# A change to a kernel

A Trainium2 kernel in Tile. Each change is traced through the code before it is run; then its result is given, and at the end why.

## The inputs

From the reference program:

~~~python
D_MODEL = 1024
BATCH = 1
SEQ = 256
DEPTH = 2
A_HEADS = 4
A_KEY_DIM = 128
A_VAL_DIM = 128
A_KEY_WIDTH = A_HEADS * A_KEY_DIM
A_WIDTH = A_HEADS * A_VAL_DIM
HGRN_CHUNK = 64
B_WIDTH = D_MODEL - A_WIDTH
B_BLOCKS = 8
B_BLOCK_DIM = B_WIDTH // B_BLOCKS
B_CONV = 4
RG_C = 8.0
C_HEADS = 16
C_HEAD_DIM = D_MODEL // C_HEADS
Q_BLOCK = 128
D_FF = 2816
FFN_CONV = 3
EPS = 1e-6
N_EVEN = (DEPTH + 1) // 2
N_ODD = DEPTH // 2
EVEN_SIZES = (A_KEY_WIDTH, A_KEY_WIDTH, A_WIDTH, A_WIDTH, B_WIDTH, B_WIDTH)
EVEN_IN = sum(EVEN_SIZES)
ODD_SIZES = (D_MODEL, D_MODEL, D_MODEL, C_HEADS)
ODD_IN = sum(ODD_SIZES)
N_MIXERS = 2
N_EVEN_2 = (DEPTH + 1) // 2
N_ODD_2 = DEPTH // 2
MLA_HEADS = 16
QK_NOPE = 64
QK_ROPE = 32
V_DIM = 64
Q_LORA = 384
KV_LORA = 256
MLA_IN = Q_LORA + KV_LORA + QK_ROPE
ROPE_THETA = 10000.0
NEG_INF = -1e30
S5_GROUP = 16
S5_GROUPS = D_MODEL // S5_GROUP
S5_STATE = 64
DT_MIN = 0.001
DT_MAX = 0.1
N_EXPERTS = 8
TOP_K = 2
D_FF_EXPERT = 3584
def setup_inputs(seed=0):
    out = dict(first_inputs(seed))
    for name, value in second_inputs(seed + 1).items():
        if name != "x":
            out[name + "_2"] = value
    return out
def setup_inputs(seed=0):
    import zlib
    import numpy as np
    out = dict(_drawn_inputs(seed))
    spreads = {}
    factors = {'hgrn_lb_logits': 4.924,
     'rg_ba': 8.0,
     'rg_bx': 8.0,
     'ffn_conv_b': 3.364,
     'mix_norm_2': 2.893,
     'mla_q_norm_2': 8.0,
     'mla_kv_norm_2': 5.224,
     's5_lambda_re_2': 64.0,
     's5_lambda_im_2': 26.824,
     's5_log_dt_2': 39.2,
     's5_b_re_2': 59.384,
     's5_b_im_2': 50.248,
     's5_c_re_2': 29.936,
     's5_c_im_2': 51.24,
     'ffn_norm_2': 3.825}
    for name, (base, spread) in spreads.items():
        noise = np.random.default_rng([zlib.crc32(name.encode()), seed]).standard_normal(out[name].shape)
        drawn = base * np.exp(spread * noise) if base else spread * noise
        out[name] = __import__('jax').numpy.asarray(drawn.astype(out[name].dtype))
    for name, factor in factors.items():
        out[name] = (out[name] * factor).astype(out[name].dtype)
    return out
~~~

## The kernel

This version passes the check below. Parts that the changes do not touch are left out, as marked.

~~~python
import math
from contextlib import ExitStack
import numpy as np
import concourse.bass as bass
import concourse.bacc as _bacc
import concourse.tile as tile
from concourse import mybir
from concourse.bass_utils import run_bass_kernel_spmd
F32 = mybir.dt.float32
F32R = mybir.dt.float32r
BF16 = mybir.dt.bfloat16
I32 = mybir.dt.int32
# ... lines 13 to 17 left out
P = 128
T = 256
D = 1024
KC = D // P
# ... lines 22 to 29 left out
SN = T // SL
HALF = P // 2
# ... lines 32 to 51 left out
        self.parts, self.at, self.n = [], {}, 0
# ... lines 53 to 55 left out
        self.at[name] = (self.n, a.shape[1])
# ... lines 57 to 60 left out
def _kpc(w, c):
    k, n = w.shape
    return np.ascontiguousarray(w.reshape(k // P, P, n // c, c).transpose(2, 1, 0, 3))
# ... lines 64 to 76 left out
def layout(I):
# ... lines 78 to 96 left out
    pk.add("foxb", fb)
# ... lines 98 to 133 left out
    o["w_ev"] = _kpc(np.concatenate(order, axis=1), 256)
# ... lines 135 to 139 left out
    w = I["odd_w_in"][0]
    o["w_oqk"] = _pairs(w[:, :1024], w[:, 1024:2048])
    o["w_ov"] = _kpc(w[:, 2048:3072], 256)
    o["w_of"] = _kpc(w[:, 3072:], 16)[0]
    o["w_oo"] = _rows(I["odd_w_out"][0], 2)
    w = I["mla_w_in_2"][0]
    o["w_mi"] = _kpc(w[:, :512], 256)
    o["w_mi2"] = _kpc(w[:, 512:], 160)[0]
    w = I["mla_w_uq_2"][0].reshape(384, 16, 96)
    w = np.concatenate(
        [w[:, :, 64:80].reshape(384, 256), w[:, :, 80:].reshape(384, 256), w[:, :, :64].reshape(384, 1024)], axis=1
    )
    o["w_uqr"] = _kpc(w[:, :512], 512)[0]
    o["w_uqn"] = _kpc(w[:, 512:], 256)
    w = I["mla_w_ukv_2"][0].reshape(256, 16, 2, 64).transpose(0, 2, 1, 3).reshape(256, 2048)
    o["w_uk"] = _kpc(w[:, :1024], 256)
    o["w_uv"] = _kpc(w[:, 1024:], 512)
# ... lines 157 to 159 left out
    o["w_s5"] = _kpc(I["s5_w_in_2"][0], 256)
# ... lines 161 to 184 left out
        self.tiles, self.per = tiles, per
# ... lines 186 to 190 left out
class Normed:
    def __init__(self, net, gain):
        self.gain, self.rb, self.early = gain, None, 3
# ... lines 194 to 200 left out
class Net:
    def __init__(self, ctx, tc, i, out, pk_at, cst_at, dbg):
# ... lines 203 to 205 left out
        pool = lambda name, bufs, **k: ctx.enter_context(tc.tile_pool(name=name, bufs=bufs, **k))
# ... lines 207 to 212 left out
        self.whi = pool("whi", 4)
        self.wlo = pool("wlo", 4)
        self.ps_acc = pool("ps_acc", 4, space=PSUM)
        self.ps_g = pool("ps_g", 2, space=PSUM)
# ... lines 217 to 227 left out
        self.before = self.cp.tile([P, P], BF16, name="before")
# ... lines 229 to 251 left out
    def g(self, name, c=None):
        a, n = self.pk_at[name]
        return self.pkt[:, a : a + n] if c is None else self.pkt[:, a + c : a + c + 1]
    def nm(self, s):
        self.n += 1
        return "%s_%d" % (s, self.n)
    def tl(self, pool, tag, shape, dt=F32, bufs=None):
        return pool.tile(shape, dt, tag=tag, name=self.nm(tag), bufs=bufs)
    def dump(self, name, ap):
# ... lines 261 to 267 stand in the diff
        n = int(np.prod(shape[1:]))
        if raw is None:
            if self.lent and self.turn_no == len(self.raws) - 1:
                pool, tag, bufs = self.lent.pop(0)
            else:
                self.turn_no += 1
                pool, tag, bufs = self.raws[self.turn_no % len(self.raws)], "raw", None
            raw = self.tl(pool, tag, [P, n], bufs=bufs)
            flat = view
            if len(shape) == 3:
                flat = view.rearrange("p a b -> p (a b)")
            elif len(shape) == 4:
                flat = view.rearrange("p a b c -> p (a b c)")
            nc.sync.dma_start(raw, flat)
        pieces = min(d for d in range(1, shape[1] + 1) if shape[1] % d == 0 and n // d <= 1024)
        his, los = [], []
        m, per = n // pieces, shape[1] // pieces
        for q in range(pieces):
            src = raw[:, q * m : (q + 1) * m]
            if q in whole:
                his.append(src.rearrange("p (a b) -> p a b", a=per))
                los.append(None)
                continue
            hi = self.tl(self.whi, "hi", [P, m], F32R)
            lo = self.tl(self.wlo, "lo", [P, m], F32R)
            with ExitStack() as held:
                if self.hold:
                    for ins in self.hold.pop(0):
                        held.enter_context(self.tc.issue_after(ins))
                self.last_lo = self.split(hi, lo, src)
            for out, t in ((his, hi), (los, lo)):
                if len(shape) == 4:
                    t = t.rearrange("p (a b c) -> p a b c", a=per, b=shape[2])
                else:
                    t = t.rearrange("p (a b) -> p a b", a=per)
                out.append(t)
        return _Pieces(his, per), _Pieces(los, per)
    def mm3(self, out, a, b, start, stop):
        (ah, al), (bh, bl) = a, b
        self.mm(out, ah, bh, start, False)
        self.mm(out, ah, bl, False, False)
        self.mm(out, al, bh, False, stop)
    def fm_tile(self, w, x, ms, kc=KC, ps=None):
        if ps is None:
            ps = self.tl(self.ps_g, "g", [P, len(ms), T])
        for n, m in enumerate(ms):
            for k in range(kc):
                self.mm3(
                    ps[:, n, :],
                    (m(w[0], k), m(w[1], k)),
                    (x[0][:, k, :], x[1][:, k, :]),
                    k == 0,
                    k == kc - 1,
                )
        return ps
    def fm_tiles(self, ws, x, ms):
        pss = [self.tl(self.ps_g, "g", [P, len(ms), T]) for _ in ws]
        for k in range(KC):
            for w, ps in zip(ws, pss):
                for n, m in enumerate(ms):
                    self.mm3(
# ... lines 329 to 332 left out
                        k == KC - 1 and n == len(ms) - 1,
                    )
        return pss
    def split(self, hi, lo, src):
        self.last_hi = self.nc.scalar.activation(hi, src, AF.Copy)
# ... lines 338 to 341 left out
        hi = self.tl(pool, "xh", [P, n, T], F32R, bufs=1)
# ... lines 343 to 359 left out
    def rstd(self, sums, warm=False):
# ... lines 361 to 366 left out
        self.normed = [first.ins, last.ins]
# ... lines 368 to 370 left out
        self.nc.scalar.activation(d, after, AF.Abs_reciprocal_sqrt, bias=self.eps, scale=0.0)
    def column(self, row, pool=None):
        ps = self.tl(self.ps_m, "m", [P, 2])
# ... lines 374 to 378 left out
    def wide(self, row, n, rows=P):
        return row[:rows].rearrange("p (o t) -> p o t", o=1).to_broadcast([rows, n, T])
# ... lines 381 to 391 left out
    def order(self, inst, before):
        self.tc.add_manual_dep(
            inst.ins,
            before.ins.name,
# ... lines 396 to 398 left out
    def feed_split(self, h, c):
        nc = self.nc
        x = self.x[:, c, :]
        hi = nc.scalar.activation(h.hi[:, c, :], x, AF.Copy, scale=self.g(h.gain, c))
# ... lines 403 to 405 left out
        nc.vector.scalar_tensor_tensor(
            h.lo[:, c, :], x, self.g(h.gain, c), h.hi[:, c, :].bitcast(F32), op0=ALU.mult, op1=ALU.subtract
        )
    def feed_sum(self, h, c):
# ... lines 410 to 413 left out
        if c == KC - 1:
            h.rb = self.rstd(h.sums)
# ... lines 416 to 419 left out
    def postnorm_add(self, acc, gain, nxt):
        with self.tc.tile_pool(name="pn", bufs=4, reuse_waits="tile") as pn, self.tc.high_priority():
            return self.postnorm_add_(pn, acc, gain, nxt)
    def postnorm_add_(self, pn, acc, gain, nxt):
# ... lines 424 to 438 left out
        rb = self.rstd(sums, True)
# ... lines 440 to 466 left out
    def even_consts(self):
# ... lines 468 to 472 left out
        z, s, s2, sp = (self.tl(tmp, n, [P, 4]) for n in ("spz", "sps", "sp2", "sp"))
# ... lines 474 to 496 left out
    def even_mix(self, ev):
# ... lines 498 to 528 left out
        ps = [fm(0)]
# ... lines 530 to 540 left out
        after = self.tc.issue_after
        for t in range(2):
            qs = q_t[:, 2 * t : 2 * t + 2, :]
            late = normed(2 + t, qs)
# ... lines 545 to 549 left out
        nc.vector.tensor_copy(self.before, self.c("before"))
# ... lines 551 to 562 left out
        nc.scalar.activation(b, b, AF.Exp, scale=-1.0)
# ... lines 564 to 596 left out
        for hp in range(2):
            ps = self.tl(self.ps_acc, "acc", [P, 2, 2, P])
            for j in range(2):
                hd = 2 * hp + j
                for tt in range(2):
                    sl = slice(tt * P, (tt + 1) * P)
# ... lines 603 to 628 left out
        on = big([P, 2, 4, P])
# ... lines 630 to 673 left out
        oa = big()
# ... lines 675 to 708 left out
    def log1p(self, out, z, s, s2):
        nc = self.nc
        nc.vector.tensor_scalar(s, z, 2.0, None, op0=ALU.add)
        nc.vector.reciprocal(s, s)
        nc.vector.tensor_tensor(s, s, z, op=ALU.mult)
        nc.vector.tensor_tensor(s2, s, s, op=ALU.mult)
        nc.vector.tensor_scalar(out, s2, 2.0 / 15.0, 2.0 / 13.0, op0=ALU.mult, op1=ALU.add)
        for k in (11, 9, 7, 5, 3, 1):
            nc.vector.tensor_tensor(out, out, s2, op=ALU.mult)
            nc.vector.tensor_scalar(out, out, 2.0 / k, None, op0=ALU.add)
        nc.vector.tensor_tensor(out, out, s, op=ALU.mult)
    def ffn(self, h, w_up, w_down, act, side={}):
        i = self.i
        with self.tc.tile_pool(name="ff", bufs=2, reuse_waits="tile") as ff:
            early = self.tl(self.ps_acc, "acc", [P, 2, T]) if h.early > 3 else None
            acc = self.acc_banks()
            held = {}
# ... lines 726 to 728 left out
            ms = [lambda t, k, m=m: t[:, k, m, :] for m in range(2)]
# ... lines 730 to 733 left out
            for j in range(NFF):
                ps = pss.pop(0) if pss else self.fm_tile(self.weights(i[w_up][j]), h, ms)
# ... lines 736 to 741 left out
                held[j] = (ah, al)
                if j in side:
                    with self.tc.issue_after(last.ins):
# ... lines 745 to 749 left out
    def conv_ffn(self, l, h, nxt, side={}):
        nc = self.nc
        def act(ff, j, ps):
            hr = self.tl(ff, "hr", [P, 2, T])
            nc.vector.tensor_tensor(hr, ps, self.wide(h.rb, 2), op=ALU.mult)
# ... lines 755 to 775 left out
    def swiglu(self, h, nxt, side={}):
        nc = self.nc
        def act(ff, j, ps):
            hr = self.tl(ff, "hr", [P, 2, T])
            nc.vector.tensor_tensor(hr, ps, self.wide(h.rb, 2), op=ALU.mult)
# ... lines 781 to 786 left out
    def plain_add(self, acc, nxt):
        with self.tc.high_priority():
# ... lines 789 to 796 left out
    def attend_probs(self, ap, qa, ka, kd, hd, f):
        nc = self.nc
        sc = self.tl(self.ps_acc, "acc", [P, 384])
        q, k = qa[:kd, hd, :], ka[:kd, hd, :]
# ... lines 801 to 814 left out
        nc.scalar.activation(p[:, 0:128], sc[:, 0:128], AF.Exp, bias=mx[:, 0:1], scale=sf[0], accum_out=sm[:, 0:1])
        nc.scalar.activation(p[:, 128:384], sc[:, 128:384], AF.Exp, bias=mx[:, 1:2], scale=sf[1], accum_out=sm[:, 1:2])
# ... lines 817 to 819 left out
        for t, sl in ((0, slice(0, 128)), (1, slice(128, 384))):
            nc.vector.tensor_scalar(p[:, sl], p[:, sl], sm[:, t : t + 1], None, op0=ALU.mult)
        return p
    def attend_values(self, ap, vt, j, po, ps):
        nc = self.nc
        pts = []
        for p in ps:
# ... lines 827 to 830 left out
            nc.scalar.activation(pts[-1], pt, AF.Copy)
# ... lines 832 to 840 left out
    def attend_pairs(self, ap, qa, ka, vt, kd, o, f=None):
        held = {}
        def step(j):
            if j < KC:
                held[j] = [self.attend_probs(ap, qa, ka, kd, hd, f) for hd in (2 * j, 2 * j + 1)]
            if j - 1 in held:
                po = self.tl(self.ps_g, "g", [P, T])
                self.attend_values(ap, vt, j - 1, po, held.pop(j - 1))
                self.split(o[0][:, j - 1, :], o[1][:, j - 1, :], po)
        return step
    def out_proj(self, acc, name, o, t):
        w = self.weights(self.i[name][t])
        self.down(acc, w, [tuple(a[:, k, :] for a in o) for k in (2 * t, 2 * t + 1)], t == 0, t == 3)
    def fox(self, h):
        nc = self.nc
        i = self.i
        with self.tc.tile_pool(name="fx", bufs=2, reuse_waits="tile") as ap:
            qa = self.tl(ap, "qa", [66, 16, T], bufs=1)
            ka = self.tl(ap, "ka", [66, 16, T], bufs=1)
            vt = self.tl(ap, "vt", [P, 2, D], bufs=1)
            nc.gpsimd.memset(qa[64:66], 1.0)
            nc.gpsimd.memset(ka[64:66], 1.0)
            w = self.weights(i["w_of"])
            fl = self.tl(self.ps_g, "g", [16, T])
            wv = self.weights(i["w_ov"][0])
            v0 = self.tl(self.ps_g, "g", [P, 2, 256])
            def values(ps, w, tt, k, start, stop):
                self.mm3(
                    ps[:, tt, :],
                    tuple(a[:, k, tt * P : (tt + 1) * P] for a in h),
                    tuple(a[:, k, :] for a in w),
# ... lines 872 to 874 left out
            for k in range(KC):
                self.mm3(fl, tuple(a[:, k, :] for a in w), tuple(a[:, k, :] for a in h), k == 0, k == KC - 1)
# ... lines 877 to 880 left out
            z = self.tl(ap, "fz", S, bufs=1)
            s1 = self.tl(ap, "fs1", S, bufs=1)
            s2 = self.tl(ap, "fs2", S, bufs=1)
            lp = self.tl(ap, "flp", S, bufs=1)
# ... lines 885 to 902 stand in the diff
                if t > 0:
                    w = self.weights(i["w_ov"][t])
                    pool, tag = (self.ps_acc, "acc") if t == 1 else (self.ps_g, "g")
                    ps = self.tl(pool, tag, [P, 2, 256])
                    for tt in range(2):
                        for k in range(KC):
                            values(ps, w, tt, k, k == 0, k == KC - 1)
                for tt in range(2):
                    nc.scalar.activation(vt[:, tt, t * 256 : (t + 1) * 256], ps[:, tt, :], AF.Copy, scale=rc[:, tt : tt + 1])
            o = self.xpair("att")
# ... lines 913 to 919 stand in the diff
                    nc.vector.tensor_tensor(ka[0:64, 2 * j + b, :], ps[r, 1, :], h.rb[r], op=ALU.mult)
                if j >= 1:
                    step(j - 1)
            step(KC - 1)
# ... lines 924 to 928 left out
    def rint_sub(self, out, v, t):
        nc = self.nc
        M = 12582912.0
        nc.vector.tensor_scalar(t, v, M, M, op0=ALU.add, op1=ALU.subtract)
        nc.vector.tensor_tensor(out, v, t, op=ALU.subtract)
    def turns(self, out, ang, shape, hi_terms=4, lo_terms=3):
        nc = self.nc
        mk = lambda n, dt=F32: self.tl(self.tmp, "tn" + n, shape, dt, bufs=1)
        hi, lo, v, t, f = mk("h"), mk("l"), mk("v"), mk("t"), mk("f")
        nc.vector.tensor_scalar(hi.bitcast(I32), ang.bitcast(I32), -4096, None, op0=ALU.bitwise_and)
        nc.vector.tensor_tensor(lo, ang, hi, op=ALU.subtract)
# ... lines 940 to 967 left out
    def rope_tables(self):
        nc = self.nc
        self.rope = []
        for f in range(2):
            ps = self.tl(self.ps_m, "m", [P, T])
            for t in range(2):
                rep = self.tl(self.tmp, "rrep", [P, 8, 16], bufs=1)
                nc.vector.tensor_copy(
                    rep,
                    self.angles[:, f, 16 * t : 16 * t + 16].rearrange("p (o r) -> p o r", o=1).to_broadcast([P, 8, 16]),
                )
                self.mm(ps[:, t * P : (t + 1) * P], rep.rearrange("p a b -> p (a b)"), self.ident, True, True)
# ... lines 980 to 986 stand in the diff
        t1 = self.tl(ap, tag, S)
        t2 = self.tl(ap, tag, S)
# ... lines 989 to 997 stand in the diff
        scale = 1.0 / math.sqrt(96.0)
        with self.tc.tile_pool(name="ml", bufs=2, reuse_waits="tile") as ap:
            qa = self.tl(ap, "qa", [96, 16, T], bufs=1)
            ka = self.tl(ap, "ka", [96, 16, T], bufs=1)
            vt = self.tl(ap, "vt", [P, 2, D], bufs=1)
            c = self.xpair("lat", 5)
            fs = []
            def lat(ps, m):
                q = m < 3
                if m in (0, 3):
                    fs.append(self.sums())
                sq = self.sq_tile()
                nc.scalar.activation(sq[:, 0, :], ps, AF.Square)
                self.mm(fs[-1], self.ones, sq[:, 0, :], m in (0, 3), m in (2, 4))
                g = self.g("qn", m) if q else self.g("kvn", m - 3)
                nc.scalar.activation(c[0][:, m, :], ps, AF.Copy, scale=g)
                nc.vector.scalar_tensor_tensor(
                    c[1][:, m, :], ps, g, c[0][:, m, :].bitcast(F32), op0=ALU.mult, op1=ALU.subtract
                )
                if m in (2, 4):
                    v = self.tl(ap, "lv", [P, T], bufs=1)
                    t = self.tl(ap, "lt", [P, T], bufs=1)
                    y = self.tl(ap, "ly%d" % m, [P, T], bufs=1)
                    nc.vector.tensor_tensor(t, h.rb, h.rb, op=ALU.mult)
                    nc.vector.scalar_tensor_tensor(v, fs[-1], 1.0 / (384 if q else 256), t, op0=ALU.mult, op1=ALU.mult)
                    nc.vector.tensor_scalar(v, v, EPS, None, op0=ALU.add)
                    nc.scalar.activation(y, v, AF.Abs_reciprocal_sqrt)
                    self.newton(y, v, t)
                    nc.vector.tensor_tensor(y, y, h.rb, op=ALU.mult)
                    fs[-1] = y
            pss = self.fm_tiles(
                [self.weights(i["w_mi"][t]) for t in range(2)],
                h,
                [lambda t, k, m=m: t[:, k, m * P : (m + 1) * P] for m in range(2)],
            )
            for t, ps in enumerate(pss):
# ... lines 1034 to 1050 stand in the diff
            nc.sync.dma_start(kd2, kro)
            for b in range(2):
                nc.sync.dma_start(
# ... lines 1054 to 1082 stand in the diff
                for tt in range(2):
                    ps = self.tl(self.ps_g, "g", [P, 512])
                    for k in range(2):
                        self.mm3(
                            ps,
                            tuple(a[:, k, tt * P : (tt + 1) * P] for a in ckv),
                            tuple(a[:, k, :] for a in w),
# ... lines 1090 to 1092 left out
                    nc.scalar.activation(vt[:, tt, n * 512 : (n + 1) * 512], ps, AF.Copy, scale=rkv[:, tt : tt + 1])
            o = self.xpair("att")
            step = self.attend_pairs(ap, qa, ka, vt, 96, o, rq)
            for t in range(4):
                wq = self.weights(i["w_uqn"][t])
                wk = self.weights(i["w_uk"][t])
                pq = self.fm_tile(wq, c, ms((0, 1)), 3)
                pk = self.fm_tile(wk, ckv, ms((0, 1)), 2)
                for m in range(2):
                    for b in range(2):
                        hd = 4 * t + 2 * m + b
                        r = slice(64 * b, 64 * b + 64)
                        nc.scalar.activation(qa[0:64, hd, :], pq[r, m, :], AF.Copy)
                        nc.vector.tensor_tensor(ka[0:64, hd, :], pk[r, m, :], fkv[r], op=ALU.mult)
# ... lines 1107 to 1115 left out
    def acc_exp(self, out, v, shape):
# ... lines 1117 to 1122 left out
        nc.vector.tensor_scalar(n, n, M, None, op0=ALU.subtract)
# ... lines 1124 to 1131 left out
    def cmul(self, outr, outi, ar, ai, br, bi, shape, pool, conj=False, im=None):
# ... lines 1133 to 1138 left out
        nc.vector.tensor_tensor(outr, t1, t2, op=ALU.add if conj else ALU.subtract)
# ... lines 1140 to 1143 left out
        im.tensor_tensor(outi, t3, t4, op=ALU.subtract if conj else ALU.add)
    def s5_coeffs(self):
# ... lines 1146 to 1172 left out
        nc.vector.tensor_scalar(am, a[:, 0, 0, :], 1.0, None, op0=ALU.subtract)
# ... lines 1174 to 1180 left out
        self.et = self.tc.dram_tile([8, P, 4, 2, P], F32, name="s5et")
        self.fd = self.tc.dram_tile([8, P, 2, 4, SL, 32], F32, name="s5fd")
    def s5_tables(self, pool, work):
# ... lines 1184 to 1197 left out
        def level(m, part, parts):
            n = 32 // parts
            js = slice(n * part, n * part + n)
            bc = lambda a: a[:, js].rearrange("p (j o) -> p j o", o=1).to_broadcast([P, n, m])
# ... lines 1202 to 1212 left out
        def small(*ms):
            for m in ms:
# ... lines 1215 to 1226 left out
    def s5_unit(self, pool, c):
# ... lines 1228 to 1231 left out
        co = lambda t, n: t[:, j].rearrange("p (j o) -> p j o", o=1).to_broadcast([P, 4, n])
        ap = lambda k, n: (co(self.apow[:, k, 0, :], n), co(self.apow[:, k, 1, :], n))
        fl = lambda t: t.rearrange("p j k h -> p j (k h)")
        halves = [slice(64 * b, 64 * b + 64) for b in range(2)]
        g = self.tl(pool, "gg", [P, 2, 4, SL, 16])
        gr, gi = g[:, 0], g[:, 1]
# ... lines 1238 to 1253 left out
        hr, hn = h[:, 0], h[:, 1]
# ... lines 1255 to 1280 left out
        ps = self.tl(self.ps_m, "m", [P, SL, 16])
# ... lines 1282 to 1300 left out
    def s5_units(self, pool, cs, steps=()):
        held = {}
# ... lines 1303 to 1311 left out
    def s5(self, h):
        nc = self.nc
        i = self.i
        with self.tc.tile_pool(name="s5", bufs=2, reuse_waits="tile") as sp:
# ... lines 1316 to 1327 left out
            ms = [lambda t, k, m=m: t[:, k, m * P : (m + 1) * P] for m in range(2)]
# ... lines 1329 to 1336 left out
            def regroup(t):
                cs = slice(2 * t, 2 * t + 2)
                U = self.tl(sp, "U", [P, 2, 4, SN])
                with self.tc.issue_after(self.last_hi.ins):
                    for q in range(SL):
                        for j in range(4):
                            nc.scalar.activation(
                                U[32 * q : 32 * q + 32, :, j, :], u[32 * j : 32 * j + 32, cs, q, :], AF.Copy
                            )
                return U
            def inner(c, ks, first, last):
                if "W%d" % c not in pcs:
                    W = self.tl(sp, "W", [P, SL, P], bufs=4)
                    nc.gpsimd.tensor_tensor(
                        W.rearrange("p k (g o) -> p k g o", g=8),
                        self.kk[:, c].rearrange("p k (x o) -> p k x o", x=1).to_broadcast([P, SL, 8, 16]),
                        self.c("gmask").rearrange("p (x g o) -> p x g o", x=1, g=8).to_broadcast([P, SL, 8, 16]),
# ... lines 1354 to 1375 left out
            def recur(c, pe):
                js = slice(4 * c, 4 * c + 4)
                bc = lambda t: t[:, js].rearrange("p (o j) n -> p o j n", o=1).to_broadcast(S)
                cs, sn = bc(self.cosn), bc(self.sinn)
                ro = self.tl(sp, "ro", [P, 4, SN])
                nc.gpsimd.tensor_copy(ro, self.rho[:, js].rearrange("p (j o) -> p j o", o=1).to_broadcast([P, 4, SN]))
                nc.gpsimd.memset(ro[:, :, 0:1], 0.0)
# ... lines 1383 to 1387 left out
                for ri, op in ((0, ALU.add), (1, ALU.subtract)):
                    nc.vector.tensor_tensor(t1[:, ri, :, hi], t1[:, ri, :, hi], t2[:, ri, :, hi], op=op)
                    nc.vector.tensor_tensor_scan(
                        z[:, ri].rearrange("p j n -> p (j n)"),
                        ro.rearrange("p j n -> p (j n)"),
# ... lines 1393 to 1402 left out
                nc.vector.tensor_tensor(X[:, 0], t3[:, 0], t4[:, 0], op=ALU.subtract)
# ... lines 1404 to 1434 left out
            ws = [self.weights(i["w_s5"][t]) for t in range(2)]
            for t, ps in enumerate(self.fm_tiles(ws, h, ms)):
                project(t, ps)
            for t in range(2, 4):
                w = self.weights(i["w_s5"][t])
                Us[t - 2] = regroup(t - 2)
                project(t, self.fm_tile(w, h, ms))
# ... lines 1442 to 1444 left out
            for c in range(KC):
                with ExitStack() as held:
                    if last is not None:
                        held.enter_context(self.tc.issue_after(last.ins))
# ... lines 1449 to 1456 left out
                with self.tc.issue_after(last.ins):
# ... lines 1458 to 1465 left out
    def glu(self, gp, y):
        nc = self.nc
        rt = self.rt
        wr = self.tl(gp, "wr", [P, KC, 8])
        nc.gpsimd.dma_start(wr, self.i["w_rt"])
        gr = self.tl(gp, "gr", [P, D], bufs=1)
        nc.gpsimd.dma_start(gr, self.i["mgn"].to_broadcast([P, D]))
        gain = self.g("ffnn1").rearrange("p (k e) -> p k e", e=1).to_broadcast([P, KC, 8])
        nc.gpsimd.tensor_tensor(wr, wr, gain, op=ALU.mult)
        hh = self.tl(rt, "hth", [P, 2, D], F32R)
        hl = self.tl(rt, "htl", [P, 2, D], F32R)
        xo = self.x.rearrange("p (q a) t -> p q a t", a=2)
        lp = self.tl(self.ps_acc, "acc", [P, 2, 8])
        ss = self.tl(self.ps_m, "m", [P, 2])
        def token_major(p):
            ps = self.tl(self.ps_acc, "acc", [P, 2, 2, P])
            for t in range(2):
                for c in range(2):
                    nc.tensor.transpose(ps[:, t, c, :], self.x[:, 2 * p + c, t * P : (t + 1) * P], self.ident)
            sl = slice(2 * p * P, 2 * p * P + 2 * P)
            ps = ps.rearrange("p t c k -> p t (c k)")
            nc.scalar.activation(xo[:, p], ps, AF.Copy)
            hn = self.tl(gp, "hn", [P, 2, 2 * P], bufs=2)
            eng = nc.gpsimd if p == 3 else nc.vector
            eng.tensor_tensor(
                hn, xo[:, p], gr[:, sl].rearrange("p (o k) -> p o k", o=1).to_broadcast([P, 2, 2 * P]), op=ALU.mult
            )
            self.turned = nc.scalar.activation(hh[:, :, sl], hn, AF.Copy)
            eng.tensor_tensor(hl[:, :, sl], hn, hh[:, :, sl].bitcast(F32), op=ALU.subtract)
        def summed(j):
            x = self.x[:, j, :]
            for t in range(2):
                self.mm(lp[:, t, :], x[:, t * P : (t + 1) * P], wr[:, j, :], j == 0 and t == 0, j == KC - 1 and t == 1)
            sq = self.tl(gp, "sq", [P, T], bufs=2)
            nc.scalar.activation(sq, x, AF.Square)
            for t in range(2):
# ... lines 1502 to 1506 left out
        ms = [lambda t, k, m=m: t[:, k, m, :] for m in range(2)]
        pss = self.fm_tiles([self.weights(self.i["w_gl"][j]) for j in range(2)], y, ms)
        for j in range(KC):
            ps = pss.pop(0) if pss else self.fm_tile(self.weights(self.i["w_gl"][j]), y, ms)
# ... lines 1511 to 1518 left out
        return self.route(gp, lp, ss, hh, hl, xo)
    def route(self, gp, lg, ss, hh, hl, xo):
# ... lines 1521 to 1524 left out
        eq, oh1, oh2, lg2 = mk("eq"), mk("o1"), mk("o2"), mk("l2")
        m, ix = mk("m", [P, 2, 2]), mk("ix", [P, 2, 1])
        io = self.c("iota")[:, 0:8].rearrange("p (t e) -> p t e", t=1).to_broadcast(S)
        def first(oh, src, n):
            nc.vector.tensor_reduce(m[:, :, n : n + 1], src, axis=AX.X, op=ALU.max)
            nc.vector.tensor_tensor(eq, src, m[:, :, n : n + 1].to_broadcast(S), op=ALU.is_lt)
            nc.vector.scalar_tensor_tensor(eq, eq, 8.0, io, op0=ALU.mult, op1=ALU.add)
            nc.vector.tensor_reduce(ix, eq, axis=AX.X, op=ALU.min)
            nc.vector.tensor_tensor(oh, io, ix.to_broadcast(S), op=ALU.is_equal)
        first(oh1, lg, 0)
        nc.vector.scalar_tensor_tensor(lg2, oh1, -3.0e38, lg, op0=ALU.mult, op1=ALU.add)
        first(oh2, lg2, 1)
        sel, selb = mk("sl"), self.tl(mp, "rtsb", S, BF16)
        nc.vector.tensor_tensor(selb, oh1, oh2, op=ALU.add)
        nc.vector.tensor_tensor(sel, oh1, oh2, op=ALU.add)
        pos = mk("ps")
        ps = self.tl(self.ps_g, "g", [P, 3, 8])
        self.mm(ps[:, 2, :], self.onesb, selb[:, 0, :], True, False)
        self.mm(ps[:, 2, :], self.onesb, selb[:, 1, :], False, False)
        self.mm(ps[:, 0, :], self.before, selb[:, 0, :], False, False)
        self.mm(ps[:, 1, :], self.before, selb[:, 1, :], False, False)
        self.mm(ps[:, 1, :], self.onesb, selb[:, 0, :], False, True)
        seats, rank = self.ranked(gp, mk, ps[:, 2, :])
        nc.vector.scalar_tensor_tensor(pos, ps[:, 0:2, :], 1.0, sel, op0=ALU.add, op1=ALU.mult)
        nc.vector.tensor_scalar(pos, pos, 1.0, None, op0=ALU.subtract)
        posp = mk("pp")
        self.routed = self.seated(gp, seats, posp, pos)
        with self.tc.issue_after(self.routed.ins):
            who, most = self.names(gp, mk, seats, ps[:, 2, :])
            comb = self.gates(mk, S, ss, m, oh1, oh2)
            combp = mk("cp", [P, 2, 8, 2])
            self.seated(gp, seats, combp[:, :, :, 0], comb[:, :, :, 0])
            nc.vector.tensor_copy(combp[:, :, :, 1], comb[:, :, :, 1])
        return hh, hl, xo, posp, combp, (pos, comb, rank, who, most)
    def ranked(self, gp, mk, cnt):
        nc = self.nc
        S = [P, 8, 8]
        row = lambda t: t.rearrange("p (a e) -> p a e", a=1).to_broadcast(S)
        col = lambda t: t.rearrange("p (a e) -> p a e", e=1).to_broadcast(S)
# ... lines 1564 to 1572 left out
    def seated(self, gp, seats, out, src):
        S = [P, 2, 8, 8]
        t = self.tl(gp, "seat", S, bufs=1)
        self.nc.vector.tensor_tensor(
            t,
            seats.rearrange("p (o a) e -> p o a e", o=1).to_broadcast(S),
            src.rearrange("p t (o e) -> p t o e", o=1).to_broadcast(S),
# ... lines 1580 to 1582 left out
    def names(self, gp, mk, seats, cnt):
        nc = self.nc
        S = [P, 8, 8]
        row = lambda t: t.rearrange("p (a e) -> p a e", a=1).to_broadcast(S)
# ... lines 1587 to 1596 left out
        nc.vector.tensor_scalar(n2[:, :, 0], n2[:, :, 0], float(HALF), None, op0=ALU.subtract)
# ... lines 1598 to 1602 left out
    def gates(self, mk, S, ss, m, oh1, oh2):
# ... lines 1604 to 1606 left out
        nc.vector.tensor_tensor(g[:, :, 1:2], m[:, :, 1:2], m[:, :, 0:1], op=ALU.subtract)
        for t in range(2):
            nc.scalar.activation(g[:, t, 1:2], g[:, t, 1:2], AF.Exp, scale=rc[:, t : t + 1])
# ... lines 1610 to 1613 left out
        nc.vector.tensor_tensor(oh1, oh1, g[:, :, 0:1].to_broadcast(S), op=ALU.mult)
        nc.vector.tensor_tensor(oh2, oh2, g[:, :, 1:2].to_broadcast(S), op=ALU.mult)
        nc.vector.tensor_tensor(comb[:, :, :, 0], oh1, oh2, op=ALU.add)
        nc.vector.tensor_copy(comb[:, :, :, 1], rc.rearrange("p (t e) -> p t e", e=1).to_broadcast(S))
        return comb
    def expert_picks(self, mp, e0, pos, kinds):
# ... lines 1620 to 1623 left out
        for b, small in enumerate(kinds):
            at = pos[:, :, e0 + b : e0 + b + 1]
            if small:
                S = [P, 2, 2, HALF]
                out = pe[:, :, b, :].rearrange("p t (a j) -> p t a j", a=2)
                io = self.c("iota")[:, 0:HALF].rearrange("p (a b j) -> p a b j", a=1, b=1).to_broadcast(S)
                at = at.rearrange("p t (a b) -> p t a b", a=1).to_broadcast(S)
                xg.append(self.tl(mp, "xgs", [P, KC, P], F32R, bufs=2))
            else:
                S = [P, 2, P]
                out = pe[:, :, b, :]
                io = self.c("iota").rearrange("p (a j) -> p a j", a=1).to_broadcast(S)
                at = at.to_broadcast(S)
# ... lines 1637 to 1639 left out
    def expert_gather(self, picks, r, q):
        nc = self.nc
        pe, xg, kinds = picks
        for part, src in enumerate(r[:2]):
            ps = self.tl(self.ps_m, "m", [P, 2, 2, P])
            for c in range(2):
                cc = 2 * q + c
                for t in range(2):
                    self.mm(
                        ps[:, c, 0 : len(kinds)], src[:, t, cc * P : (cc + 1) * P], pe[:, t], t == 0, t == 1
                    )
            for e, small in enumerate(kinds):
                if small:
                    sl = slice(HALF * part, HALF * part + HALF)
                    dst, src_ = xg[e][:, 2 * q : 2 * q + 2, sl], ps[:, :, e, sl]
                else:
                    dst, src_ = xg[e][:, part, 2 * q : 2 * q + 2, :], ps[:, :, e, :]
                if part == 0:
                    nc.scalar.activation(dst, src_, AF.Copy)
                else:
                    nc.vector.tensor_copy(dst, src_)
    def expert_spread(self, mp, picks, e0, comb):
# ... lines 1662 to 1664 left out
        for e in range(len(picks[2])):
# ... lines 1666 to 1672 left out
            nc.scalar.activation(pet, ps[:, 0:2, :], AF.Copy)
# ... lines 1674 to 1682 left out
    def expert_ffn(self, mp, small, first, e, xg, gs, hooks, final):
        nc = self.nc
        i = self.i
        py = [self.tl(self.ps_g, "g", [P, 512]) for _ in range(2)]
        hts = {}
        def downs(c):
            ht = hts.pop(c)
            for q in range(2):
                w = self.weights(i["w_md"][e, 2 * c + q])
# ... lines 1692 to 1694 left out
                for kk, n in order:
                    f = 4 * c + 2 * q + kk
                    ws = tuple(a[:, kk, 512 * n : 512 * n + 512] for a in w)
                    if small:
                        self.mm_small(py[n], ht[:, 2 * q + kk, :], ws, f == 0, f == 27)
                    else:
                        self.mm3(py[n], tuple(a[:, 2 * q + kk, :] for a in ht), ws, f == 0, f == 27)
        after = self.tc.issue_after
        pend = None
        def turned(c, pt):
# ... lines 1705 to 1772 left out
    def expert_scatter(self, mp, y, pet, xo, ss=None):
# ... lines 1774 to 1784 left out
    def experts(self, mp, r, out):
        nc = self.nc
        xo = r[2]
# ... lines 1788 to 1816 left out
    def leftover(self, mp, r, out):
        nc = self.nc
        xo = r[2]
# ... lines 1820 to 1825 left out
        nc.vector.tensor_scalar(base, base, float(P), None, op0=ALU.add)
# ... lines 1827 to 1854 left out
def mixers(n, tc, upto):
# ... lines 1856 to 1872 left out
    with tc.tile_pool(name="s5p", bufs=1, reuse_waits="tile") as sp:
# ... lines 1874 to 1881 left out
    with tc.tile_pool(name="s5t", bufs=2, reuse_waits="tile") as st:
        with tc.tile_pool(name="s5p", bufs=1, reuse_waits="tile") as sp:
# ... lines 1884 to 1888 left out
def dense(ctx, n, tc, upto):
# ... lines 1890 to 1894 left out
    n.rt = ctx.enter_context(tc.tile_pool(name="rt", bufs=1, side="right", reuse_waits="tile"))
    n.tmp = n.rt
    rm = ctx.enter_context(tc.tile_pool(name="rawm", bufs=RAWS, side="right", reuse_waits="tile"))
    n.ry = ctx.enter_context(tc.tile_pool(name="ry", bufs=1, side="right", reuse_waits="tile"))
    with tc.tile_pool(name="gl", bufs=2, reuse_waits="tile") as gp:
# ... lines 1900 to 1911 left out
def kernel(**I):
    I = {k: np.asarray(v) for k, v in I.items()}
    arrays, pk_at, cst_at = layout(I)
    nc = _bacc.Bacc("TRN2", target_bir_lowering=False, num_devices=1)
    ins = {
# ... lines 1917 to 1925 left out
~~~

## The check

Each version is built for the chip and then run in the instruction-level simulator with its race detector on. The run must end, and the outputs must be finite and agree with the reference within bounds. A version can fail by a data race, a semaphore race, a deadlock, NaN or inf, wrong values, a read of memory that it has not written, or a refusal by the build. The simulator fills memory that was never written with NaN and refuses most reads of bytes that still belong to an earlier tile. Tile gives a tile its slot at its first write; tiles of one tag take their slots in the order in which the code first writes them, while other ready work may be reordered; a deadlock over slots is found when the kernel is built. The race detector takes semaphore waits and drains, with what follows from them, as order. Queue order serves between TensorE's matmuls and transposes, except in the row-tile case below; on another engine it does not order a compute instruction's write after an earlier compute instruction's read, whatever the distance. It also counts as data races, when nothing orders them, two engines on one PSUM bank and 32-partition quadrant, reads included; two matmuls from different row tiles of one tiling mode into one bank and quadrant; and two Pool instructions in which different Q7 cores both read or both write the same 16 partitions, the cores being counted from each operand's start partition. A wait on an engine's compute instruction covers its earlier compute instructions. Most reads of SBUF or PSUM bytes last written under another tensor's name are refused, padding included.

## Change 1, to the kernel above

~~~diff
--- before.py
+++ after.py
@@ -261,7 +261,8 @@
         if name in self.dbg:
             self.nc.sync.dma_start(self.dbg[name], ap)
     def mm(self, out, lhsT, rhs, start, stop):
-        return self.nc.tensor.matmul(out, lhsT, rhs, start=start, stop=stop)
+        self.last_mm = self.nc.tensor.matmul(out, lhsT, rhs, start=start, stop=stop)
+        return self.last_mm
     def weights(self, view, raw=None, whole=()):
         nc = self.nc
         shape = list(view.shape)
@@ -885,18 +886,19 @@
             one = self.tl(ap, "fone", S, bufs=1)
             cc = self.tl(ap, "fcc", [16, 2, T], bufs=1)
             nc.gpsimd.memset(one, 1.0)
-            nc.vector.tensor_tensor(f, fl, h.rb[:16], op=ALU.mult)
-            nc.vector.tensor_scalar(f, f, self.g("foxb")[:16], None, op0=ALU.add)
-            nc.vector.scalar_tensor_tensor(z, f, -1.0, f, op0=ALU.mult, op1=ALU.min)
-            nc.scalar.activation(z, z, AF.Exp)
-            self.log1p(lp, z, s1, s2)
-            nc.vector.scalar_tensor_tensor(f, f, 0.0, lp, op0=ALU.min, op1=ALU.subtract)
-            nc.vector.tensor_tensor_scan(cc[:, 0, :], one, f, 0.0, op0=ALU.mult, op1=ALU.add)
-            nc.vector.tensor_scalar(cc[:, 1, :], cc[:, 0, :], -1.0, None, op0=ALU.mult)
-            cd = self.tc.dram_tile([16, 2, T], F32, name="foxc")
-            nc.sync.dma_start(cd, cc)
-            nc.sync.dma_start(qa[64:65], cd[:, 0, :].rearrange("(o h) t -> o h t", o=1))
-            nc.sync.dma_start(ka[65:66], cd[:, 1, :].rearrange("(o h) t -> o h t", o=1))
+            with self.tc.high_priority():
+                nc.vector.tensor_tensor(f, fl, h.rb[:16], op=ALU.mult)
+                nc.vector.tensor_scalar(f, f, self.g("foxb")[:16], None, op0=ALU.add)
+                nc.vector.scalar_tensor_tensor(z, f, -1.0, f, op0=ALU.mult, op1=ALU.min)
+                nc.scalar.activation(z, z, AF.Exp)
+                self.log1p(lp, z, s1, s2)
+                nc.vector.scalar_tensor_tensor(f, f, 0.0, lp, op0=ALU.min, op1=ALU.subtract)
+                nc.vector.tensor_tensor_scan(cc[:, 0, :], one, f, 0.0, op0=ALU.mult, op1=ALU.add)
+                nc.vector.tensor_scalar(cc[:, 1, :], cc[:, 0, :], -1.0, None, op0=ALU.mult)
+                cd = self.tc.dram_tile([16, 2, T], F32, name="foxc")
+                nc.sync.dma_start(cd, cc)
+                nc.sync.dma_start(qa[64:65], cd[:, 0, :].rearrange("(o h) t -> o h t", o=1))
+                nc.sync.dma_start(ka[65:66], cd[:, 1, :].rearrange("(o h) t -> o h t", o=1))
             rc = self.column(h.rb)
             for t in range(4):
                 ps = v0
@@ -913,7 +915,10 @@
             step = self.attend_pairs(ap, qa, ka, vt, 66, o)
             for j in range(KC):
                 w = self.weights(i["w_oqk"][j])
-                ps = self.fm_tile(w, h, [lambda t, k, m=m: t[:, k, m, :] for m in range(2)])
+                with ExitStack() as held:
+                    if j == 2:
+                        held.enter_context(self.tc.issue_after(self.last_mm.ins))
+                    ps = self.fm_tile(w, h, [lambda t, k, m=m: t[:, k, m, :] for m in range(2)])
                 for b in range(2):
                     r = slice(64 * b, 64 * b + 64)
                     nc.vector.scalar_tensor_tensor(qa[0:64, 2 * j + b, :], ps[r, 0, :], 0.125, h.rb[r], op0=ALU.mult, op1=ALU.mult)
@@ -980,7 +985,7 @@
             tab = self.act.tile([P, T], F32, name="rope%d" % f, bufs=1)
             nc.vector.tensor_copy(tab, ps)
             self.rope.append(tab)
-    def rotate(self, ap, tag, n, rows, a, b, oa, ob):
+    def rotate(self, ap, tag, n, rows, a, b, oa, ob, then=None):
         nc = self.nc
         S = [rows, n, T]
         sn, cs = (self.wide(t, n, rows) for t in self.rope)
@@ -989,9 +994,13 @@
         nc.vector.tensor_tensor(t1, a, cs, op=ALU.mult)
         nc.vector.tensor_tensor(t2, b, sn, op=ALU.mult)
         nc.vector.tensor_tensor(oa, t1, t2, op=ALU.subtract)
+        if then:
+            then(0)
         nc.vector.tensor_tensor(t1, b, cs, op=ALU.mult)
         nc.vector.tensor_tensor(t2, a, sn, op=ALU.mult)
         nc.vector.tensor_tensor(ob, t1, t2, op=ALU.add)
+        if then:
+            then(1)
     def mla(self, h):
         nc = self.nc
         i = self.i
@@ -1034,17 +1043,28 @@
                 for m in range(2):
                     lat(ps[:, m, :], 2 * t + m)
             w = self.weights(i["w_mi2"])
-            ps = self.fm_tile(w, h, [lambda t, k: t[:, k, 0:P]])
-            lat(ps[:, 0, :], 4)
             kp = self.tl(self.ps_g, "g", [32, T])
             for k in range(KC):
                 self.mm3(kp, tuple(a[:, k, P:160] for a in w), tuple(a[:, k, :] for a in h), k == 0, k == KC - 1)
+            wr = self.weights(i["w_uqr"])
+            ms = lambda r: [lambda t, k, m=m: t[:, k, m * P : (m + 1) * P] for m in r]
+            pa = self.fm_tile(wr, c, ms((0, 1)), 3)
+            pb = self.fm_tile(wr, c, ms((2, 3)), 3)
             kps = self.tl(ap, "kps", [32, T], bufs=1)
             nc.vector.tensor_tensor(kps, kp, h.rb[:32], op=ALU.mult)
             kd1 = self.tc.dram_tile([32, T], F32, name="kpe1")
             nc.sync.dma_start(kd1, kps)
             kab = self.tl(ap, "kab", [16, 2, T], bufs=1)
             nc.sync.dma_start(kab, kd1.rearrange("(b r) t -> r b t", b=2))
+            ab = self.tl(ap, "cg", [P, 2, 2, T])
+            ro = self.tl(ap, "cg", [P, 2, 2, T])
+            qd = [self.tc.dram_tile([P, 2, T], F32, name="qpe%d" % b) for b in range(2)]
+            with self.tc.high_priority():
+                nc.scalar.activation(ab[:, 0], pa, AF.Copy)
+                nc.scalar.activation(ab[:, 1], pb, AF.Copy)
+                self.rotate(
+                    ap, "cgt", 2, P, ab[:, 0], ab[:, 1], ro[:, 0], ro[:, 1], lambda b: nc.sync.dma_start(qd[b], ro[:, b])
+                )
             kro = self.tl(ap, "kro", [16, 2, T], bufs=1)
             self.rotate(ap, "rt", 1, 16, kab[:, 0:1, :], kab[:, 1:2, :], kro[:, 0:1, :], kro[:, 1:2, :])
             kd2 = self.tc.dram_tile([16, 2, T], F32, name="kpe2")
@@ -1054,29 +1074,20 @@
                     ka[64 + 16 * b : 80 + 16 * b],
                     kd2[:, b, :].rearrange("r (o t) -> r o t", o=1).to_broadcast([16, 16, T]),
                 )
+            for b in range(2):
+                for a in range(2):
+                    nc.sync.dma_start(
+                        qa[64 + 16 * b : 80 + 16 * b, 8 * a : 8 * a + 8, :],
+                        qd[b][:, a, :].rearrange("(h r) t -> r h t", r=16),
+                    )
+            ps = self.fm_tile(w, h, [lambda t, k: t[:, k, 0:P]])
+            lat(ps[:, 0, :], 4)
             fq, fkv = fs
             rkv = self.column(fkv)
             rq = self.column(fq)
             nc.vector.tensor_scalar(rq, rq, scale, None, op0=ALU.mult)
-            w = self.weights(i["w_uqr"])
-            ms = lambda r: [lambda t, k, m=m: t[:, k, m * P : (m + 1) * P] for m in r]
-            pa = self.fm_tile(w, c, ms((0, 1)), 3)
-            pb = self.fm_tile(w, c, ms((2, 3)), 3)
-            ab = self.tl(ap, "cg", [P, 2, 2, T])
-            nc.scalar.activation(ab[:, 0], pa, AF.Copy)
-            nc.scalar.activation(ab[:, 1], pb, AF.Copy)
-            ro = self.tl(ap, "cg", [P, 2, 2, T])
-            self.rotate(ap, "cgt", 2, P, ab[:, 0], ab[:, 1], ro[:, 0], ro[:, 1])
             d = self.tl(self.tmp, "rsd", [P, 1])
             nc.scalar.activation(d, rq[:, 0:1], AF.Exp, scale=0.0)
-            qd = self.tc.dram_tile([P, 2, 2, T], F32, name="qpe")
-            nc.sync.dma_start(qd, ro)
-            for b in range(2):
-                for a in range(2):
-                    nc.sync.dma_start(
-                        qa[64 + 16 * b : 80 + 16 * b, 8 * a : 8 * a + 8, :],
-                        qd[:, b, a, :].rearrange("(h r) t -> r h t", r=16),
-                    )
             ckv = tuple(t[:, 3:5, :] for t in c)
             for n in range(2):
                 w = self.weights(i["w_uv"][n])
~~~

### Trace

1. The hunks, in the diff's order.
- `mm`: stores `self.last_mm`, returns the same instruction.
- `fox`: gate chain on `f, z, lp, cc`, DRAM tile `foxc` and the rows `qa[64:65]`, `ka[65:66]` now inside `high_priority()`.
- `fox` loop: at `j == 2`, `fm_tile` is traced under `issue_after(self.last_mm.ins)`; PSUM tag "g".
- `rotate`: optional `then` callback after `oa` and after `ob`.
- `mla`: `kp` first, then `wr = self.weights(i["w_uqr"])`, `pa`, `pb`; "cg" tiles and rotation moved up; DRAM tile `qpe` becomes `qpe0`, `qpe1`.
- `mla`: the `qa` row loads move up; `ps = self.fm_tile(w, h, ...)` and `lat(..., 4)` move below them; the old block goes. Tags touched include "hi", "lo", "raw", "g", "cg", "cgt".

2. `mm`. The return value is still the matmul instruction, so callers that use it see no change. Outside `mm`, the new attribute is read in one printed place only, the `fox` loop. Closed by `return self.last_mm`.

3. `fox` gate chain. Does the priority block alter any operand? Each instruction has the same operands in the same order, and `fl` is written by the `mm3(fl, ...)` loop before it. The memsets `qa[64:66]` and `ka[64:66]` are traced earlier and the row DMAs overwrite rows 64 and 65 later; Tile tracks write after write. `cd` is written by `nc.sync.dma_start(cd, cc)` and read by the next two DMAs, a tracked dependence. Priority changes order only among ready work. Closed.

4. `fox` loop, `j == 2`. What is `self.last_mm` then? Trip 0: `fm_tile`, no step. Trip 1: `fm_tile`, then `step(0)`, which traces `attend_probs` for heads 0 and 1. The score lines are partly left out, but whatever the latest `mm` is, it was traced no later than trip 1's end. Trip 2's `weights` is outside the block; only the matmuls get the edge. The edge points from earlier code to later code on TensorE. Could it close a slot cycle? The scores of heads 0 and 1 take "acc" tiles and read `qa`, `ka` written from trips 0's `ps`, none of which waits for trip 2's matmuls. No cycle is visible. Closed by the position of `step(j - 1)` at the end of the trip.

5. `rotate` with `then`. `then(0)` issues `nc.sync.dma_start(qd[0], ro[:, 0])` after `oa = ro[:, 0]` is written; `then(1)` after `ob = ro[:, 1]`. Shapes: `ro[:, b]` is [128, 2, 256] and `qd[b]` is [P, 2, T]. The other call passes no callback. Both sides are fp32, and HWDGE does no cast. Closed.

6. `mla`, indices of the DRAM side. Old element `qd[:, b, a, :]` is the new `qd[b][:, a, :]`, [128, 256], rearranged to [16, 8, 256]; the destination `qa[64+16b : 80+16b, 8a : 8a+8, :]` is [16, 8, 256]. Same bytes, and each half is written whole before being read. Closed.

7. `mla`, inputs of `pa`, `pb`. They read `c[:, k, :]` for k = 0, 1, 2. `lat` for m = 0..3 has run in the loop over `pss` (2t + m, t = 0, 1). So chunks 0..2 are written; only chunk 4 comes from the moved `lat`, read later through `ckv` (3:5). Also `fs`: m = 3 appends the second sum, m = 4 finishes it, and `fq, kfv` style unpacking `fq, fkv = fs` stays after `lat(..., 4)`. Closed as to data.

8. `mla`, weight slots. `w` is now live across the load of `wr`. How many pieces does each take? Pools: `self.whi = pool("whi", 4)`, `self.wlo = pool("wlo", 4)`.
- `w_mi2`: `_kpc(w[:, 512:], 160)[0]`, so [128, 8, 160], n = 1280. d = 1 gives 1280 > 1024; d = 2 gives 640. Two pieces, w0 (k 0..3) and w1 (k 4..7).
- `w_uqr`: 384 rows, `_kpc(w[:, :512], 512)[0]`, so [128, 3, 512], n = 1536. d = 1 gives 1536 > 1024; the next divisor of 3 is 3, giving 512. Three pieces, wr0, wr1, wr2, one per k.
`whole` is empty, so each piece takes one "hi" and one "lo" tile. Together 2 + 3 = 5 against 4 slots in each tag. The constant fits the older code: two `w_mi` loads of [128, 8, 256] are 2048 elements, two pieces each, exactly 4; and in the older order the last read of `w` preceded `wr`'s matmuls.

9. Does wr2 get a slot? Tiles w0, w1, wr0, wr1 fill the four. wr2's first write needs one released. wr0 is read by `pa` at k = 0 and by `pb` at k = 0; could wr0 or wr1 be released early and serve wr2? `pa` and `pb` take two "g" tiles of `ps_g`, bufs 2. `fm_tile` runs n outer, k inner: n = 0 k = 0 (wr0), k = 1 (wr1), k = 2 (wr2), then n = 1 k = 0 again reads wr0. If TensorE keeps code order, nothing of n = 1 runs before wr2. If the scheduler lets ready matmuls pass, `pa` and `pb` could do all their k = 0 parts and then k = 1, releasing wr0 or wr1. The accumulate groups share a bank per tile, `start` at k = 0 of n = 1 clearing the bits of the bank: the Trainium skill's PSUM page says `first_mm` clears the whole 2 KiB bank on the written quadrants. `pa` is [128, 2, 256] fp32 = 2 KiB, one bank, and a write tracked per bank on the same tile keeps n = 1's matmuls behind n = 0's k = 2 as write after write. So wr0 is not released before wr2 exists.

10. Can w0 or w1 be released? Their last readers are in the moved `ps = self.fm_tile(w, h, [lambda t, k: t[:, k, 0:P]])`, k = 0..3 on w0 and 4..7 on w1. Could the scheduler issue those matmuls early, since `h` and `w` are ready? The `ps` tile has tag "g", with first writes in code order: kp, pa, pb, ps. With two slots: kp takes one, pa the other, pb takes kp's after the `kps` read. ps needs pa or pb released. pa's release waits for `nc.scalar.activation(ab[:, 0], pa, AF.Copy)`, which waits for pa's k = 2 matmuls, which need wr2. pb is the same with `ab[:, 1]` and k = 2.

11. The cycle in full: wr2's "hi" slot -> release of w0 or w1 -> the matmuls of `ps` -> a "g" slot -> release of pa or pb -> their k = 2 matmuls -> wr2. High priority on the two copies does not help, as they are not ready. The "lo" tag repeats the cycle.

12. Remaining places. "cg" has two tiles with bufs 2; "cgt" has t1 and t2. The `kpe` path depends on `kp` only. Removed `qpe` block leaves no dangling reader. `rq` and `d` keep their order. No further fault.

13. Weighing. The data paths, the DRAM split and the `issue_after` edge close. The fault met first is the slot cycle: five pieces against four slots while `ps` is queued behind `pa` and `pb` in a two-slot PSUM tag. It depends on no timing, and a deadlock over slots is found when the kernel is built. Forecast: deadlock.

Verdict before the run: it deadlocks (chance of passing: 4 in 100).

### Result

The version deadlocked.

~~~text
DeadlockException: Deadlock detected!
Tile hi_1326_8760 (needed by I-8762, InstActivation from kernel.py::338) is waiting for a slot of tag 'hi' of pool 'whi' (bufs=4); all of that tag's slots are held by hi_1316_8717, hi_1318_8721, hi_1322_8752, hi_1324_8756.
Tile raw_1361_8941 (needed by I-8942, InstDMACopy from kernel.py::282) is waiting for a slot of tag 'raw' of pool 'raw' (bufs=3); all of that tag's slots are held by raw_1321_8750, raw_1349_8895, raw_1354_8917.
Tile g_1339_8841 (needed by I-8842, InstMatmult from kernel.py::264) is waiting for a slot of tag 'g' of pool 'ps_g' (bufs=2); all of that tag's slots are held by g_1328_8764, g_1329_8783.
If the tiles on a line above must be live at the same time, raise bufs= for their tag or give some of them another tag.
  line 1931, in kernel: with tile.TileContext(nc) as tc:
~~~

## Trying a fix

Steps 8 to 11 found this fault. hi_1326_8760 is wr2; hi_1316_8717 and hi_1318_8721 are w0 and w1, hi_1322_8752 and hi_1324_8756 wr0 and wr1. g_1339_8841 is the late ps, behind pa and pb. One repair is to let w's last readers run without pa's or pb's release.

~~~diff
--- before.py
+++ after.py
@@ -1047,4 +1047,5 @@
             for k in range(KC):
                 self.mm3(kp, tuple(a[:, k, P:160] for a in w), tuple(a[:, k, :] for a in h), k == 0, k == KC - 1)
+            ps = self.fm_tile(w, h, [lambda t, k: t[:, k, 0:P]], ps=self.tl(self.ps_acc, "acc", [P, 1, T]))
             wr = self.weights(i["w_uqr"])
             ms = lambda r: [lambda t, k, m=m: t[:, k, m * P : (m + 1) * P] for m in r]
@@ -1081,5 +1082,4 @@
                         qd[b][:, a, :].rearrange("(h r) t -> r h t", r=16),
                     )
-            ps = self.fm_tile(w, h, [lambda t, k: t[:, k, 0:P]])
             lat(ps[:, 0, :], 4)
             fq, fkv = fs
~~~

The matmuls that read w0 and w1 are now traced before wr and write an "acc" tile, so both weight pieces are released without pa or pb. The "g" order becomes kp, pa, pb, and pb needs only the kps read. The early rotation and the late lat stay. The risk is an "acc" slot held by a left-out line, since ps stays live until lat; four slots and no printed holder across mla make that unlikely. Chance of passing: 88 in 100.

The patched version passed the check.

The run confirms that the slot cycle is gone and that the left-out holders of "acc" leave a slot for `ps`; on the second point the forecast rested on left-out lines. The patched version was not run on a chip. The patch cures the fault. It gives up having the `ps` matmuls traced behind `pa` and `pb`, and holds an "acc" slot until `lat`. Another place to mend is the load: splitting `w_mi2` in `layout` by columns, 128 for `ps` and 32 for `kp`, would leave one piece live until the late `ps`.

## Why change 1 failed

The rule comes from the message: a tile whose tag has all its slots held waits for a release, and when each release itself depends on that waiting tile, the build finds a deadlock. The code gives the counts. Before the change, the last reads of `w` were traced ahead of the `wr` load, and `ps` and `kp` took their "g" slots before `pa` and `pb`, so nothing that released `w` waited for `wr`.

On a chip. The build stops while the instructions are being ordered, so no program exists and nothing reaches a chip.

The trace in hindsight. The forecast was right; steps 8, 10 and 11 decided it, and the passing run of the patched version agrees.

Step 12 is false in "The `kpe` path depends on `kp` only": `kps` also reads `h.rb[:32]`, and the rotation reads `self.rope`. Nothing follows from it.

Step 9's "as write after write" means queue order only: between two TensorE accesses to one PSUM bank of one tile Tile adds no wait. Its conclusion stands, since the message shows that the first two `wr` pieces stayed held. Step 11's "The "lo" tag repeats the cycle" fits the count, but the message names only `hi`. Step 4 rested partly on left-out score lines.

To carry over. When a change keeps one loaded weight live across another load, add up the pieces of both against the tag's buffers, then check whether the instructions that would release the first wait, through a PSUM slot as here or through anything else, for instructions that need the second.
